# A change to a kernel

A Trainium2 kernel in raw Bass. Each change is traced through the code before it is run; then its result is given, and at the end why.

## The inputs

From the reference program:

~~~python
D_MODEL = 1024
BATCH = 1
SEQ = 256
DEPTH = 1
DEC_BATCH = 8
DEC_SEQ = 8
PAST_LEN = 2048
PAGE_SIZE = 128
MIX_WIDTH = D_MODEL
POOL_WIDTH = MIX_WIDTH // 2
POOL_WINDOWS = (2, 4, 8, 16)
POOL_GROUPS = len(POOL_WINDOWS)
POOL_GROUP_DIM = POOL_WIDTH // POOL_GROUPS
POOL_MAX = max(POOL_WINDOWS)
DN_WIDTH = MIX_WIDTH - POOL_WIDTH
DN_HEAD_DIM = 128
DN_HEADS = DN_WIDTH // DN_HEAD_DIM
CONV_W = 4
DN_CHUNK = 64
IN_WIDTH = POOL_WIDTH + 4 * DN_WIDTH + 2 * DN_HEADS
N_EXPERTS = 32
TOP_K = 4
D_FF = D_MODEL
SWIGLU_LIMIT = 7.0
SWIGLU_ALPHA = 1.702
MOE_BLOCK = 128
PLE_DIM = 256
NORM_EPS = 1e-6
kernel_name = "hybrid_pool_gdn_moe_ple_step"
~~~

The reference program's inputs, by name, type and shape:

~~~text
x_prompt: float32 [1, 256, 1024]
x_sample: float32 [8, 8, 1024]
state_pool: float32 [1, 8, 15, 512]
state_conv: float32 [1, 8, 3, 1536]
state_ssm: float32 [1, 8, 4, 128, 128]
p_prompt: float32 [1, 1, 256, 256]
p_sample: float32 [1, 8, 8, 256]
ln_mix: float32 [1, 1024]
w_in: float32 [1, 1024, 2568]
pool_w: float32 [1, 4, 128, 128]
pool_scale: float32 [1, 512]
conv_w: float32 [1, 4, 1536]
a_log: float32 [1, 4]
dt_bias: float32 [1, 4]
dn_norm: float32 [1, 128]
w_out: float32 [1, 1024, 1024]
ln_moe: float32 [1, 1024]
router_w: float32 [1, 1024, 32]
router_b: float32 [1, 32]
w_gate: float32 [1, 32, 1024, 1024]
b_gate: float32 [1, 32, 1024]
w_up: float32 [1, 32, 1024, 1024]
b_up: float32 [1, 32, 1024]
w_down: float32 [1, 32, 1024, 1024]
b_down: float32 [1, 32, 1024]
ln_ple: float32 [1, 1024]
w_ple_gate: float32 [1, 1024, 1024]
w_ple: float32 [1, 256, 1024]
final_norm: float32 [1024]
~~~

## The kernel

This version passes the check below. Parts that the changes do not touch are left out, as marked.

~~~python
from contextlib import ExitStack
import concourse.bass as bass
from concourse import mybir
F32 = mybir.dt.float32
I32 = mybir.dt.int32
BF16 = mybir.dt.bfloat16
ALU = mybir.AluOpType
ACT = mybir.ActivationFunctionType
AX_X = mybir.AxisListType.X
P = 128
D_MODEL = 1024
KT = D_MODEL // P
SEQ = 256
DB, DS = 8, 8
NSAMP = DB * DS
T = SEQ + NSAMP
TILES = [(0, P), (P, P), (SEQ, NSAMP)]
NT = len(TILES)
# ... lines 19 to 21 left out
PH = max(WINDOWS) - 1
HEADS = 4
CONV = 4
CH = CONV - 1
QKV_T = 3 * HEADS
IN_W = POOL_W + 4 * HEADS * P + 2 * HEADS
NB_IN = 5
E = 32
# ... lines 30 to 35 left out
CAP = 64
PAIRS = E // 2
TURNS = PAIRS // 2
MID = TURNS // 2
EPAD = E + 2
RING = 8
SLOT = 4096
CPM = 4
CPP = 3 * CPM
NCH = PAIRS * CPP
TURN = 2 * CPP
UEW = (PH + SEQ) + DB * (PH + DS)
QEW = (CH + SEQ) + DB * (CH + DS)
# ... lines 49 to 55 stand in the diff
VU = [12, 13, 14, 15, 0, 1, 2, 3]
NORMED = [4, 5, 6, 7, 0, 1, 2, 3]
ORDER = [0, 2, 1]
def chain(eng, own):
    counts = {}
    def step(ins, s=None, value=None):
        s = own if s is None else s
        counts[s.name] = counts.get(s.name, 0) + 1
        ins.then_inc(s, 1)
        eng.wait_ge(s, counts[s.name] if value is None else value)
    return step
def trunk_kernel(nc, d, o):
    with ExitStack() as ctx:
        def sb(name, shape, dt=F32):
            return ctx.enter_context(nc.sbuf_tensor(name, shape, dt))
        def sem(name):
            return ctx.enter_context(nc.semaphore(name))
        ring = sb("ring", [P, RING, SLOT])
        X = sb("x_resid", [P, NT * D_MODEL])
        H = sb("h_region", [P, QKV_T * T])
        HT = sb("ht_region", [P, KT * T])
        Q = sb("q_region", [P, QKV_T * QEW])
        U = sb("u_region", [P, PG * UEW])
# ... lines 79 to 85 left out
        ident3 = sb("ident3", [3 * E, EPAD])
        lmask = sb("lmask", [P, LEVELS, P])
        iotaf = sb("iotaf", [P, P])
        vecs = sb("vecs", [P, 77])
        wrout = sb("wrout", [P, KT, E])
        small = sb("small", [P, 160])
        rank = sb("rank", [P, EPAD, NT])
        gate = sb("gate", [P, EPAD, NT])
# ... lines 94 to 98 left out
        PS = ctx.enter_context(nc.psum_tensor("ps", [P, 8, 512], F32))
# ... lines 100 to 140 left out
        def sample_cols(v, c, hist, lo=None, n=DS):
            lo = hist if lo is None else lo
# ... lines 143 to 149 left out
        vN = Q[:, 1536:3072].rearrange("p (t h d) -> p t h d", t=NT, h=HEADS)
        S1 = Q[:, 3072:3584].rearrange("p (h d) -> p h d", h=HEADS)
        kqS = Q[:, 3584:4096].rearrange("p (h t) -> p h t", h=HEADS)
# ... lines 153 to 156 left out
        s0 = ring[:, 7, :].rearrange("p (b h e) -> p b h e", b=DB, h=HEADS)
        tilepart = [(causal, ones, 0, P), (causal, ones, P, P), (segcausal, seg, SEQ, NSAMP)]
        st_conv = ring[0:DB * CH, 7, 0:QKV_T * P]
# ... lines 160 to 165 stand in the diff
        gbuf, ubuf, sbuf_, hidf = (Q[:, i * 1024:(i + 1) * 1024] for i in range(4))
        hidT = hidf.rearrange("p (k s) -> p k s", k=KT)
        ybuf = U[:, 0:1024]
        Ssel = U[:, 1024:1408].rearrange("p (t s) -> p t s", t=NT)
        Sgat = U[:, 1408:1792].rearrange("p (t s) -> p t s", t=NT)
# ... lines 171 to 174 left out
        def rt(i):
            return Q[:, T + i * 96:T + 96 + i * 96].rearrange("p (t e) -> p t e", t=NT)
        logT = Q[0:E, 0:T]
        Lg, gtm, eqm, cum, sel, exq = (rt(i) for i in range(6))
        m8 = Q[:, 1700:1724].rearrange("p (t e) -> p t e", t=NT)
        ngt = Q[:, 1724:1727]
        den = Q[:, 1727:1730]
        cnt = Q[:, 1730:1762]
        flg = Q[:, 1762:1826].rearrange("p (e b) -> p e b", b=2)
        pos = Q[:, 1826:1890]
        evec = Q[:, 1890:1954].rearrange("p (e b) -> p e b", b=2)
# ... lines 186 to 191 stand in the diff
        wpg = ring[:, 2:4, :].rearrange("p s (k f) -> p (s k) f", k=4)
        ppb = ring[:, 4, 0:3072].rearrange("p (t f) -> p t f", t=NT)
        sg3 = Q[:, 0:3072].rearrange("p (t f) -> p t f", t=NT)
# ... lines 195 to 205 left out
        chunk_in = [sem(f"chunk_in{c}") for c in range(TURN)]
# ... lines 207 to 211 left out
        chunk_used = sem("chunk_used")
# ... lines 213 to 226 left out
        v_step = sem("v_step")
        a_step = sem("a_step")
        g_step = sem("g_step")
        v_mark = sem("v_mark")
        a_mark = sem("a_mark")
        VM = {n: i + 1 for i, n in enumerate(
# ... lines 233 to 249 left out
        ssm_stored = sem("ssm_stored")
        hist_stored = sem("hist_stored")
        s0_stored = sem("s0_stored")
        v_loop = sem("v_loop")
        v_ov = sem("v_ov")
        pair_sel = sem("pair_sel")
        g_act = sem("g_act")
        sig_act = sem("sig_act")
        up_act = sem("up_act")
        y_act = sem("y_act")
        ovy_act = sem("ovy_act")
# ... lines 261 to 266 stand in the diff
        uses, fills = {}, [0] * 8
        def use(name, bank):
            uses[name] = (bank, fills[bank])
# ... lines 270 to 331 left out
        def can_fill(eng, name):
            b, k = uses[name]
            if k:
                eng.wait_ge(drained[b], k)
        def is_filled(eng, name):
            b, k = uses[name]
            eng.wait_ge(filled[b], k + 1)
        def is_drained(eng, name):
            b, k = uses[name]
            eng.wait_ge(drained[b], k + 1)
        def fsem(name):
            return filled[uses[name][0]]
# ... lines 344 to 354 stand in the diff
            return ring[:, c % RING, :].rearrange("p (a k f) -> p a k f", a=2, k=2)
        def ov_chunk(e, c):
            w = chunk_src["gud"[c // 2]][bass.ds(e, 1)]
# ... lines 358 to 361 left out
        def _(sp):
# ... lines 363 to 375 left out
            sp.dma_start(alog, d["a_log"][0:1, :].broadcast_to([P, HEADS])).then_inc(smalls_in, 16)
            sp.dma_start(dtb, d["dt_bias"][0:1, :].broadcast_to([P, HEADS])).then_inc(smalls_in, 16)
# ... lines 378 to 380 left out
            for i, b in enumerate(IN_ORDER):
                sp.dma_start(ring[:, i, :].rearrange("p (k c) -> p k c", k=KT),
                             d["w_in"][0, :, b * 512:(b + 1) * 512].rearrange("(k p) c -> p k c", p=P)
                             ).then_inc(win_in[i], 16)
            sp.dma_start(wrout[:, :, :], d["router_w"][0].rearrange("(k p) e -> p k e", p=P)).then_inc(smalls_in, 16)
            sp.wait_ge(h_ready, NT)
            sp.dma_start(poolw, d["pool_w"][0].rearrange("g c e -> c g e")).then_inc(poolw_in, 16)
            is_drained(sp, "vec"), is_drained(sp, "sc"), is_drained(sp, "sp")
            sp.dma_start(s0, d["state_ssm"][0].rearrange("b h d e -> d b h e")).then_inc(s0_in, 16)
            sp.dma_start(ring[:, 5, :].rearrange("p (k f) -> p k f", k=4),
# ... lines 391 to 397 stand in the diff
            is_drained(sp, "oT0")
            for t in ORDER:
                t0, n = TILES[t]
                src = d["x_prompt"][0, t0:t0 + n] if t < 2 else d["x_sample"].rearrange("b s d -> (b s) d")
                sp.dma_start(x3[0:n, t, :], src).then_inc(xagain_in[t], 16)
            is_drained(sp, "oT2"), is_drained(sp, "oT1")
            for m, n in enumerate(("b_gate", "b_up", "b_down")):
# ... lines 405 to 431 stand in the diff
                for c in range(OV_CHUNKS):
                    sp.wait_ge(chunk_used, MID * TURN - RING + c + 1)
                    sp.wait_ge(ov_used, j * OV_CHUNKS + c + 1)
                    sp.dma_start(ring[:, c, :].rearrange("p (k f) -> p k f", k=4), ov_chunk(e, c)
                                 ).then_inc(ovch_in[c], 16)
            with sp.Fori(0, OV_FIRST) as j:
                with sp.If(j < n_ov):
                    overflow_block(j)
            with sp.If(n_ov > OV_FIRST):
# ... lines 441 to 451 stand in the diff
                src = d["p_prompt"][0, 0, t0:t0 + n] if t < 2 else d["p_sample"][0].rearrange("b s d -> (b s) d")
                sp.dma_start(pin[0:n, t, :], src).then_inc(tail_in, 16)
            sp.dma_start(wple, d["w_ple"][0].rearrange("(k p) f -> p k f", p=P)).then_inc(tail_in, 16)
            sp.dma_start(wpg, d["w_ple_gate"][0].rearrange("(k p) f -> p k f", p=P)).then_inc(wpg_in, 16)
            sp.dma_start(fnb, d["final_norm"].rearrange("(a f) -> a f", a=1).broadcast_to([P, D_MODEL])
                         ).then_inc(fnb_in, 16)
            for t, (t0, n) in enumerate(TILES):
                sp.wait_ge(v_mark, VM[f"yout{t}"])
# ... lines 460 to 463 left out
            sp.wait_ge(ssm_stored, 16)
        @block.gpsimd
        def _(pool):
# ... lines 467 to 483 left out
            sv = seg[:, :].rearrange("p (b s) -> p b s", b=DB)
# ... lines 485 to 518 left out
            for c in range(PG):
# ... lines 520 to 522 left out
                for k in range(c + 1):
                    off = 1 << k
# ... lines 525 to 544 left out
        def _(act):
# ... lines 546 to 565 left out
            for c in range(QKV_T):
                ins = a.activation(sample_cols(qe, c, CH, 0, CH), scv[:, c], ACT.Copy)
                step(ins, dsem("sc") if c == QKV_T - 1 else None, uses["sc"][1] + 1)
            is_filled(act, "sp")
            spv = bank("sp")[:, 0:PG * DB * PH].rearrange("p (c b r) -> p c b r", c=PG, b=DB)
            for c in range(PG):
                ins = a.activation(sample_cols(ue, c, PH, 0, PH), spv[:, c], ACT.Copy)
                step(ins, dsem("sp") if c == PG - 1 else None, uses["sp"][1] + 1)
# ... lines 574 to 580 left out
            def evacuate(c):
# ... lines 582 to 584 left out
                if c >= 16:
                    step(a.activation(zT[:, c - 16, :], src[:, 0:T], ACT.Silu), dsem(name), uses[name][1] + 1)
                    return
                v, cc, hist = (ue, c, PH) if c < 4 else (qe, c - 4, CH)
# ... lines 589 to 591 left out
            act.wait_ge(v_mark, VM["ba"])
# ... lines 593 to 595 left out
            act.wait_ge(v_mark, VM["sp_in"])
# ... lines 597 to 608 left out
            act.wait_ge(v_mark, VM["gcs"])
# ... lines 610 to 639 left out
            for t, (t0, n) in enumerate(TILES):
                act.wait_ge(v_mark, VM[f"diff{t}"])
# ... lines 642 to 648 left out
            act.wait_ge(v_mark, VM["S2"])
            act.dma_start(o[4][0, 0].rearrange("h d e -> d h e"), S1).then_inc(ssm_stored, 16)
            for t in ORDER:
                t0, n = TILES[t]
                act.wait_ge(v_mark, VM[f"x2{t}"])
# ... lines 654 to 657 left out
            step(a.activation(logT, bank("lg")[0:E, 0:T], ACT.Identity, bias=rb), dsem("lg"), uses["lg"][1] + 1)
            act.wait_ge(v_mark, VM["m8"])
            step(a.activation(exq[:, :, :], exq[:, :, :], ACT.Exp), a_mark, AM["exq"])
            act.wait_ge(v_mark, VM["S0"])
# ... lines 662 to 665 left out
            def turns(lo, hi):
                with act.Fori(lo, hi) as i:
                    for half in range(2):
                        def lstep(ins, s, v):
                            ins.then_inc(s, 1)
                            act.wait_ge(s, v)
                        def aux(k, out, in_):
                            l = 13 * half + k
                            b, m = 6 + l % 2, l // 2
                            act.wait_ge(filled[b], base[b] + 1 + m + i * 13)
                            lstep(a.activation(out, in_, ACT.Copy), drained[b], base[b] + 1 + m + i * 13)
                        act.wait_ge(g_act, i * 2 + half + 2)
                        lstep(a.activation(sbuf_, gbuf, ACT.Sigmoid, scale=ALPHA), sig_act, i * 2 + half + 1)
                        aux(0, xg[:, 0:512], PS[:, 6 + (13 * half) % 2, :])
                        aux(1, xg[:, 512:1024], PS[:, 6 + (13 * half + 1) % 2, :])
                        aux(8, hidf[:, 0:512], PS[:, 6 + (13 * half + 8) % 2, :])
                        aux(9, hidf[:, 512:1024], PS[:, 6 + (13 * half + 9) % 2, :])
                        aux(10, SgT[1 - half][:, :, :],
                            PS[:, 6 + (13 * half + 10) % 2, 0:384].rearrange("p (t s) -> p t s", t=NT))
                        act.wait_ge(chunk_used, i * TURN + (half + 1) * CPP)
                        lstep(a.activation(ybuf, PS[:, 4:6, :].rearrange("p b f -> p (b f)"), ACT.Copy),
                              y_act, i * 2 + half + 2)
            turns(0, MID)
            act.wait_ge(v_mark, VM["table"])
            n_ov = act.value_load(ov_n[0:1, 0:1], min_val=0, max_val=OV_MAX)
            def overflow_block(j):
                def ovaux(k, out, in_, last=False):
                    b, m = k % 2, k // 2
                    act.wait_ge(ov_filled[b], 1 + m + j * OV_USES)
                    ins = a.activation(out, in_, ACT.Copy)
                    ins.then_inc(ov_drained[b], 1)
# ... lines 697 to 707 left out
                a.activation(gbuf, PS[:, 4:6, :].rearrange("p b f -> p (b f)"), ACT.Copy).then_inc(ovy_act, 1)
# ... lines 709 to 722 left out
            for t, (t0, n) in enumerate(TILES):
                act.wait_ge(v_mark, VM[f"moe{t}"])
# ... lines 725 to 730 left out
            for t, (t0, n) in enumerate(TILES):
# ... lines 732 to 736 left out
                act.wait_ge(v_mark, VM[f"y{t}"])
# ... lines 738 to 741 left out
        def _(pe):
            mm = nc.tensor.matmul
# ... lines 744 to 750 left out
            def tr(out, in_):
                n = in_.shape[0]
                return nc.tensor.transpose(out, in_, ident[0:n, 0:n])
            pe.wait_ge(consts, 1)
            pe.wait_ge(vecs_in, 16 * 6)
            tr(fill("vec")[:, 0:77], vrows).then_inc(fsem("vec"), 1)
# ... lines 757 to 764 left out
            last.then_inc(fsem("sp"), 1)
            def transposes(prefix, ready=None, order=range(NT)):
                for t in order:
                    t0, n = TILES[t]
                    if ready:
                        pe.wait_ge(v_mark, VM[f"{ready}{t}"])
                    for hf in range(2):
                        ps = fill(f"{prefix}{t}{hf}")
                        for k in range(4):
                            c0 = (hf * 4 + k) * P
# ... lines 775 to 788 left out
            def project(c):
# ... lines 790 to 799 left out
                if c % 4 == 3:
                    is_filled(pe, name)
                    pe.nop().then_inc(win_used, 1)
# ... lines 803 to 806 left out
            pe.wait_ge(v_mark, VM["g"])
# ... lines 808 to 817 left out
            for i in range(8):
# ... lines 819 to 821 left out
                mm(ps[:, 0:T], ones[:, :], sqb[i % 2], start=True, stop=True).then_inc(fsem(f"ss{i}"), 1)
# ... lines 823 to 871 left out
            for t, (t0, n) in enumerate(TILES):
                pe.wait_ge(v_mark, VM[f"U{t}"])
# ... lines 874 to 876 left out
                last.then_inc(fsem(f"T{t}"), 1)
                if t < 2:
                    pre, c0 = (("kN", 4), ("vN", 8))[t]
# ... lines 880 to 884 left out
            for s in range(1, LEVELS):
                ts = [t for t in range(NT) if t < 2 or s < 3]
                for t in ts:
                    n = TILES[t][1]
                    sc = scratch[t]
                    if s == 1:
                        is_drained(pe, f"T{t}")
# ... lines 892 to 908 left out
            pe.wait_ge(v_mark, VM["kd"])
# ... lines 910 to 923 left out
            def turn_outputs(t):
                t0, n = TILES[t]
                pe.wait_ge(v_mark, VM[f"rs{t}"])
# ... lines 927 to 989 left out
            pe.wait_ge(v_mark, VM["sel"])
# ... lines 991 to 998 left out
            def gather(k0, fills):
                for hf in range(2):
                    ps, sm_ = fills(k0 + hf)
                    for t in range(NT):
                        last = mm(ps, Ssel[:, t, :], h3[:, t, hf * 512:(hf + 1) * 512], start=(t == 0), stop=(t == NT - 1))
                    last.then_inc(sm_, 1)
            def turn(k0, fills, src):
                for hf in range(2):
                    ps, sm_ = fills(k0 + hf)
                    for k in range(4):
                        c0 = (hf * 4 + k) * P
                        last = tr(ps[:, k * P:(k + 1) * P], src[:, c0:c0 + P])
                    last.then_inc(sm_, 1)
            state_update(3)
# ... lines 1013 to 1022 stand in the diff
                            pe.wait_ge(drained[b], base[b] + m + i * 13)
                            return PS[:, b, :], filled[b]
                        def product(c0, b0, lhs, bias):
                            for hf in range(2):
                                mm(PS[:, b0 + hf, :], ind[:, half, :],
                                   biases[bias][:, hf * 512:(hf + 1) * 512], start=True, stop=False, skip_group_check=True)
                            for c in range(c0, c0 + CPM):
                                pe.wait_ge(chunk_in[half * CPP + c], i * 32 + 32)
                                w = slot(half * CPP + c)
# ... lines 1032 to 1043 stand in the diff
                        if n_ov is not None and half == 0:
                            for s in ov_drained:
                                pe.wait_ge(s, n_ov * OV_USES + 1)
                        pe.wait_ge(g_act, pair + 1)
                        product(0, 0, xgT, 0)
                        pe.wait_ge(up_act, pair + 1)
                        product(CPM, 2, xgT, 1)
                        pe.wait_ge(pair_sel, pair + 2)
                        gather(0, aux)
                        pe.wait_ge(y_act, pair + 1)
                        pe.wait_ge(v_mark, VM["ybuf_zero"])
                        for t, (t0, n) in enumerate(TILES):
                            for hf in range(2):
                                ps, sm_ = aux(2 + 2 * t + hf)
                                mm(ps[0:n, :], SgT[1 - half][:, t, 0:n], ybuf[:, hf * 512:(hf + 1) * 512],
                                   start=True, stop=True).then_inc(sm_, 1)
                        pe.wait_ge(hid_act, pair + 1)
# ... lines 1061 to 1070 stand in the diff
                        ps, sm_ = fillb(t, hf)
                        mm(ps[0:n, :], sg[:, t, 0:n], y[:, hf * 512:(hf + 1) * 512], start=True, stop=True
                           ).then_inc(sm_, 1)
            pe.wait_ge(pair_sel, 1)
# ... lines 1075 to 1077 left out
            turn(2, lambda k: (fill(names[k]), fsem(names[k])), xg)
# ... lines 1079 to 1084 left out
            for b in (6, 7):
                pe.wait_ge(drained[b], base[b] + 13 * MID)
            pe.wait_ge(y_act, 2 * MID + 1)
            for s in ov_drained:
                pe.nop().then_inc(s, 1)
            pe.wait_ge(v_mark, VM["table"])
            n_ov = pe.value_load(ov_n[0:1, 0:1], min_val=0, max_val=OV_MAX)
            def overflow_block(j):
# ... lines 1093 to 1120 left out
                def turn_gates(k0):
                    for k, ts in ((k0, (0, 1)), (k0 + 1, (2,))):
                        ps, sm_ = ovaux(k)
                        for q, t in enumerate(ts):
                            last = tr(ps[:, q * P:(q + 1) * P], Sgat[:, t, :])
                        last.then_inc(sm_, 1)
# ... lines 1127 to 1129 left out
                pe.wait_ge(ov_next, j + 1)
# ... lines 1131 to 1135 left out
                turn(16, ovaux, xg)
                turn_gates(18)
            with pe.Fori(0, OV_FIRST) as j:
                with pe.If(j < n_ov):
                    overflow_block(j)
            with pe.If(n_ov > OV_FIRST):
# ... lines 1142 to 1148 stand in the diff
            for k in range(2):
                ps = fill(f"pT{k}")
                for t, (t0, n) in enumerate(TILES):
                    last = tr(ps[:, t0:t0 + n], pin[0:n, t, k * P:(k + 1) * P])
# ... lines 1153 to 1169 left out
        def _(dve):
# ... lines 1171 to 1174 left out
            def mark(ins, name):
                marked[0] += 1
                assert VM[name] == marked[0], (name, VM[name], marked[0])
                ins.then_inc(v_mark, 1)
                dve.wait_ge(v_mark, marked[0])
            def drain(ins, name):
                step(ins, dsem(name), uses[name][1] + 1)
# ... lines 1182 to 1212 left out
            for t, (t0, n) in enumerate(TILES):
                step(v.tensor_tensor(tmp12[0:n, t, :], bav[0:n, t, HEADS:2 * HEADS], dtb[0:n, :], ALU.add))
                ins = v.tensor_copy(beta[0:n, t, :], bav[0:n, t, 0:HEADS])
                drain(ins, "ba") if t == NT - 1 else step(ins)
# ... lines 1217 to 1219 left out
            def conv(c):
# ... lines 1221 to 1223 left out
                for out, col in ((ct[:, c, 0:SEQ], lambda j: qe[:, c, j:j + SEQ]),
# ... lines 1225 to 1227 left out
                    for j in range(1, CONV):
                        ins = v.scalar_tensor_tensor(out=out, in0=col(j), scalar=vec("conv_w", j * QKV_T + c),
# ... lines 1230 to 1240 left out
            for t, (t0, n) in enumerate(TILES):
                step(v.tensor_copy(gc[0:n, t, :], bank("gcs")[0:n, t * 4:t * 4 + 4]))
                ins = v.tensor_copy(egl[0:n, t, :], bank("gcs")[0:n, 12 + t * 4:16 + t * 4])
                drain(ins, "gcs") if t == NT - 1 else step(ins)
            mark(v.tensor_tensor(kdec[:, :, :], egl[:, :, :], gc[:, :, :], ALU.subtract), "gcs")
            for i in range(8 + 1):
                if i < 8:
                    f = float(P) if NORMED[i] < 4 else 1.0
                    is_filled(dve, f"ss{i}")
                    drain(v.tensor_scalar(rnb[i % 3], bank(f"ss{i}")[:, 0:T], f, f * EPS, ALU.mult, ALU.add), f"ss{i}")
# ... lines 1251 to 1276 left out
            for g in range(PG):
                is_filled(dve, f"pm{g}")
                drain(v.tensor_scalar(hT[:, g, :], bank(f"pm{g}")[:, 0:T], vec("pool_scale", g), None, ALU.mult), f"pm{g}")
            def ps4(name, n, m):
                return bank(name)[0:n, 0:HEADS * m].rearrange("p (h t) -> p h t", h=HEADS)
            for t, (t0, n) in enumerate(TILES):
                D = scratch[t][0]
                is_filled(dve, f"G{t}")
                drain(v.tensor_tensor(D, ps4(f"G{t}", n, n), over(gc[0:n, t, :], HEADS, n), ALU.subtract), f"G{t}")
                mark(v.tensor_scalar(D, D, 0.0, None, ALU.min), f"diff{t}")
            for t, (L, one, t0, n) in enumerate(tilepart):
# ... lines 1288 to 1291 left out
                drain(v.tensor_tensor(N, ps4(f"kk{t}", n, n), D, ALU.mult), f"kk{t}")
# ... lines 1293 to 1299 left out
            for t, (t0, n) in enumerate(TILES):
                is_filled(dve, f"T{t}")
                drain(v.tensor_copy(scratch[t][4], ps4(f"T{t}", n, n)), f"T{t}")
            for s in range(1, LEVELS):
# ... lines 1304 to 1309 left out
                for t in ts:
                    n = TILES[t][1]
                    for nm, m in ((f"Q{s}{t}", 4), (f"QT{s}{t}", 3)):
                        if nm in uses:
                            is_filled(dve, nm)
                            drain(v.tensor_tensor(scratch[t][m], scratch[t][m], ps4(nm, n, n), ALU.subtract), nm)
                if s == 3:
# ... lines 1317 to 1320 left out
                    drain(v.tensor_tensor(vN[0:NSAMP, 2], vN[0:NSAMP, 2], oN[2], ALU.subtract), "R2k")
# ... lines 1322 to 1324 left out
                if s == 4:
                    for t, (t0, n) in enumerate(TILES):
                        is_drained(dve, f"kN{t}")
                        ins = v.tensor_tensor(kN[0:n, t], kN[0:n, t], over(kdec[0:n, t, :], HEADS, P), ALU.mult)
# ... lines 1329 to 1361 left out
            drain(v.tensor_tensor(vN[:, 1], vN[:, 1], E1, ALU.subtract), "kS1")
# ... lines 1363 to 1370 left out
            drain(v.tensor_tensor(oN[2], ps4("o2", NSAMP, P), qS2, ALU.add), "o2")
            output_norm(2)
            is_filled(dve, "o1")
            drain(v.tensor_tensor(oN[1], ps4("o1", P, P), T1, ALU.add), "o1")
# ... lines 1375 to 1383 left out
            def state_add(h):
                dve.wait_ge(g_ready, PG + h + 1)
                for q in range(2):
                    nm = f"ns{h}{'ab'[q]}"
                    is_filled(dve, nm)
                    sv = s0[:, 4 * q:4 * q + 4, h, :]
                    drain(v.tensor_tensor(sv, sv, ps4(nm, P, P), ALU.add), nm)
            output_turned(1)
            def add_projection(t):
                t0, n = TILES[t]
                dve.wait_ge(xagain_in[t], 16)
                for hf in range(2):
# ... lines 1396 to 1398 left out
                    drain(v.tensor_tensor(xs, product_of("op", t, hf), xs, ALU.add), nm)
# ... lines 1400 to 1424 left out
            for t, (t0, n) in enumerate(TILES):
                ins = v.tensor_copy(Lg[0:n, t, :], bank("lgT")[0:n, t * E:(t + 1) * E])
                drain(ins, "lgT") if t == NT - 1 else step(ins)
# ... lines 1428 to 1443 left out
            step(v.tensor_reduce(den, exq[:, :, :], AX_X, ALU.add))
            step(v.tensor_scalar(den, den, 1e-30, None, ALU.max))
            step(v.reciprocal(den, den))
            mark(v.tensor_tensor(gate[:, 0:E, :].rearrange("p e t -> p t e"), exq[:, :, :],
                                 den.unsqueeze(2).broadcast_to([P, NT, E]), ALU.mult), "gates")
            is_filled(dve, "rk")
            rkv = bank("rk")[:, 0:NT * E].rearrange("p (t e) -> p t e", t=NT)
            rankv = rank[:, 0:E, :].rearrange("p e t -> p t e")
            step(v.scalar_tensor_tensor(out=exq[:, :, :], in0=rkv, scalar=1.0, in1=sel[:, :, :],
# ... lines 1453 to 1474 stand in the diff
            for nm, k0 in (("xta", 0), ("xtb", 4)):
                is_filled(dve, nm)
# ... lines 1477 to 1486 stand in the diff
            step(v.tensor_tensor(ovec, ovec, flg, ALU.mult))
            dve.wait_ge(ssm_stored, 16)
            for src, dst in ((evec, ove_f), (ovec, ov_off[:, :])):
                step(v.tensor_tensor(cmp_, pos.unsqueeze(1).broadcast_to([P, OV_MAX, 64]),
                                     iotaf[:, 1:OV_MAX + 1].unsqueeze(2).broadcast_to([P, OV_MAX, 64]), ALU.is_equal))
                step(v.tensor_tensor(cmp_, cmp_, src.rearrange("p e b -> p (e b)").unsqueeze(1)
                                     .broadcast_to([P, OV_MAX, 64]), ALU.mult))
# ... lines 1494 to 1502 stand in the diff
                        def lstep(ins):
                            cnt_[0] += 1
                            k = half * VPP + cnt_[0]
                            ins.then_inc(v_loop, 1)
                            dve.wait_ge(v_loop, i * (2 * VPP) + k)
                        def lmark(ins, s, value):
                            ins.then_inc(s, 1)
                            dve.wait_ge(s, value)
                        def aux(k, op, *args):
                            l = 13 * half + k
                            b, m = 6 + l % 2, l // 2
                            dve.wait_ge(filled[b], base[b] + 1 + m + i * 13)
# ... lines 1515 to 1528 stand in the diff
                        lstep(v.scalar_tensor_tensor(out=ubuf, in0=ubuf, scalar=1.0, in1=gbuf, op0=ALU.add, op1=ALU.mult))
                        dve.wait_ge(sig_act, pair + 1)
                        lmark(v.tensor_tensor(ubuf, ubuf, sbuf_, ALU.mult), hid_act, pair + 1)
                        for t, (t0, n) in enumerate(TILES):
                            for hf in range(2):
                                k = 2 + 2 * t + hf
                                xs = x3[0:n, t, hf * 512:(hf + 1) * 512]
# ... lines 1536 to 1543 stand in the diff
                e = dve.value_load(ov_e[0:1, bass.ds(j, 1)], min_val=0, max_val=E - 1)
                oc = [0]
# ... lines 1546 to 1552 stand in the diff
                def ovaux(k, op, *args):
                    b, m = k % 2, k // 2
                    dve.wait_ge(ov_filled[b], 1 + m + j * OV_USES)
                    op(*args).then_inc(ov_drained[b], 1)
                    dve.wait_ge(ov_drained[b], 2 + m + j * OV_USES)
                rel = small[:, 156:159]
                ostep(v.tensor_scalar(rel, rank[:, bass.ds(e, 1), :].rearrange("p a t -> p (a t)"),
                                      ov_off[:, bass.ds(j, 1)], None, ALU.subtract))
                ostep(v.tensor_tensor(Ssel, iotaf[:, :].unsqueeze(1).broadcast_to([P, NT, P]),
                                      rel.unsqueeze(2).broadcast_to([P, NT, P]), ALU.is_equal))
                ostep(v.tensor_tensor(Sgat, Ssel, gate[:, bass.ds(e, 1), :].rearrange("p a t -> p (a t)")
                                      .unsqueeze(2).broadcast_to([P, NT, P]), ALU.mult))
                omark(v.tensor_copy(ind[:, 0, :], ident3[:, bass.ds(e, 1)].broadcast_to([3 * E, P])), ov_sel)
                ovaux(2, v.tensor_tensor, *scaled_turn(PS[:, 6, :], 0))
                ovaux(3, v.tensor_tensor, *scaled_turn(PS[:, 7, :], 4))
                dve.wait_ge(ov_used, j * OV_CHUNKS + OV_CHUNKS + 2)
                omark(v.tensor_scalar(gbuf, PS[:, 0:2, :].rearrange("p b f -> p (b f)"), LIMIT, None, ALU.min), ovg_act)
                dve.wait_ge(ov_used, j * OV_CHUNKS + OV_CHUNKS + 4)
                ostep(v.tensor_scalar(ubuf, PS[:, 2:4, :].rearrange("p b f -> p (b f)"), LIMIT, -LIMIT,
                                      ALU.min, ALU.max))
                ostep(v.scalar_tensor_tensor(out=ubuf, in0=ubuf, scalar=1.0, in1=gbuf, op0=ALU.add, op1=ALU.mult))
# ... lines 1574 to 1586 stand in the diff
                        xs = x3[0:n, t, hf * 512:(hf + 1) * 512]
                        ovaux(k, v.tensor_tensor, xs, PS[0:n, 6 + k % 2, :], xs, ALU.add)
                ovaux(16, v.tensor_tensor, *scaled_turn(PS[:, 6, :], 0))
                ovaux(17, v.tensor_tensor, *scaled_turn(PS[:, 7, :], 4))
                dve.wait_ge(ov_filled[1], 10 + j * OV_USES)
                v.memset(small[:, 155:156], 0.0)
            with dve.Fori(0, OV_FIRST) as j:
                with dve.If(j < n_ov):
                    overflow_block(j)
            with dve.If(n_ov > OV_FIRST):
# ... lines 1597 to 1603 stand in the diff
                    is_filled(dve, nm)
                    xs = x3[0:n, t, hf * 512:(hf + 1) * 512]
                    drain(v.tensor_tensor(xs, bank(nm)[0:n, :], xs, ALU.add), nm)
                mark(v.memset(small[:, 159:160], 0.0), f"moe{t}")
# ... lines 1608 to 1612 left out
            for t, (t0, n) in enumerate(TILES):
                for hf in range(2):
# ... lines 1615 to 1618 left out
                    ins = v.tensor_tensor(x3[0:n, t, cs], x3[0:n, t, cs], sg3[0:n, t, cs], ALU.add)
# ... lines 1620 to 1646 left out
~~~

## The check

Each version is built for the chip and then run in the instruction-level simulator with its race detector on. The run must end, and the outputs must be finite and agree with the reference within bounds. A version can fail by a data race, a semaphore race, a deadlock, NaN or inf, wrong values, a read of memory that it has not written, or a refusal by the build. The simulator fills memory that was never written with NaN and refuses most reads of bytes that still belong to an earlier tile.

## Change 1, to the kernel above

~~~diff
--- before.py
+++ after.py
@@ -49,7 +49,7 @@
 LEVELS = 7
 OV_MAX = (T * TOPK - 1) // CAP
 OV_FIRST = 2
-OV_OFF = [CAP, CAP + P]
+WIDE = 96
 OV_CHUNKS = 6
 OV_USES = 10
 IN_ORDER = [2, 1, 3, 0, 4]
@@ -160,6 +160,7 @@
         st_pool = ring[0:DB * PH, 7, 1536:2048]
         vrows = ring[0:77, 7, 2048:2176]
         outrow = ring[:, 6, :]
+        order = wrout[:, 0:2, :].rearrange("p k e -> p (k e)").bitcast(I32)[:, 0:EPAD]
         xg = HT[:, 0:1024]
         xgT = HT[:, 1024:2048].rearrange("p (k s) -> p k s", k=KT)
         ind = HT[0:3 * E, 2048:2176].bitcast(BF16).rearrange("p (b s) -> p b s", b=2)
@@ -186,6 +187,15 @@
         ovec = Q[:, 1954:2018].rearrange("p (e b) -> p e b", b=2)
         ove_f = Q[:, 2018:2018 + OV_MAX]
         cmp_ = Q[:, 2048:2048 + OV_MAX * 64].rearrange("p (j x) -> p j x", j=OV_MAX)
+        ext = Q[:, 3300:3364].rearrange("p (w e) -> p w e", w=2)
+        onehot = Q[:, 3364:3428].rearrange("p (w e) -> p w e", w=2)
+        tmp2 = Q[:, 3428:3492].rearrange("p (w e) -> p w e", w=2)
+        top = Q[:, 3492:3508].rearrange("p (w e) -> p w e", w=2)
+        most, least = Q[:, 3508:3509], Q[:, 3509:3510]
+        two = Q[:, 3508:3510]
+        low, high = Q[:, 3510:3511], Q[:, 3511:3512]
+        first = Q[:, 3512:3544]
+        ordf = Q[:, 3544:3544 + EPAD]
         wple = ring[:, 0, 0:2048].rearrange("p (k f) -> p k f", k=2)
         pin = ring[:, 1, 0:768].rearrange("p (t f) -> p t f", t=NT)
         pT = ring[:, 1, 1024:1024 + 2 * T].rearrange("p (k t) -> p k t", k=2)
@@ -261,6 +271,7 @@
         hid_act = sem("hid_act")
         ov_sel = sem("ov_sel")
         ov_next = sem("ov_next")
+        slot_back = sem("slot_back")
         ovg_act = sem("ovg_act")
         ovs_act = sem("ovs_act")
         ovh_act = sem("ovh_act")
@@ -344,11 +355,11 @@
         def dsem(name):
             return drained[uses[name][0]]
         chunk_src = {"g": d["w_gate"][0], "u": d["w_up"][0], "d": d["w_down"][0]}
-        def load_chunk(eng, c, e, s):
+        def load_chunk(eng, c, pair_experts, s):
             cc = c % CPP
             r = (cc % CPM) * 2 * P
-            for a_ in range(2):
-                w = chunk_src["gud"[cc // CPM]][bass.ds(e + a_, 1)]
+            for a_, e in enumerate(pair_experts):
+                w = chunk_src["gud"[cc // CPM]][bass.ds(e, 1)]
                 eng.dma_start(slot(c)[:, a_], w[:, r:r + 2 * P, :].rearrange("a (k p) f -> p (a k) f", p=P)
                               ).then_inc(s, 16)
         def slot(c):
@@ -391,7 +402,7 @@
                          d["w_out"][0, 0:512].rearrange("(k p) f -> p k f", p=P)).then_inc(wout_in, 16)
             for c in range(4):
                 sp.wait_ge(win_used, c + 1)
-                load_chunk(sp, c, 0, chunk_in[c])
+                load_chunk(sp, c, (0, 1), chunk_in[c])
             sp.wait_ge(hist_stored, 16 * 4)
             sp.dma_start(ring[:, 6, :].rearrange("p (k f) -> p k f", k=4),
                          d["w_out"][0, 512:1024].rearrange("(k p) f -> p k f", p=P)).then_inc(wout_in, 16)
@@ -405,27 +416,32 @@
                 for part in range(3):
                     sp.dma_start(bias_f[part * E:(part + 1) * E, m * FF:(m + 1) * FF], d[n][0]).then_inc(bias_in, 16)
             sp.wait_ge(v_mark, VM["split"])
-            load_chunk(sp, 4, 0, chunk_in[4])
+            load_chunk(sp, 4, (0, 1), chunk_in[4])
             for c in range(5, 8):
                 if c < 7:
                     is_filled(sp, "op11")
                 else:
                     sp.wait_ge(s0_stored, 16)
-                load_chunk(sp, c, 0, chunk_in[c])
+                load_chunk(sp, c, (0, 1), chunk_in[c])
+            def experts_of(pair):
+                return [sp.value_load(order[0:1, bass.ds(pair * 2 + a_, 1)], min_val=0, max_val=E - 1) for a_ in range(2)]
+            def pair_loads(turn, half):
+                es = experts_of(turn * 2 + half)
+                for c in range(CPP):
+                    cc = half * CPP + c
+                    sp.wait_ge(chunk_used, turn * TURN + cc + 1 - RING)
+                    load_chunk(sp, cc, es, chunk_in[cc])
             def turn_loads(lo, hi):
                 with sp.Fori(lo, hi - 1) as i:
-                    for c in range(TURN):
-                        cc = (c + RING) % TURN
-                        e = i * 4 + 4 * ((c + RING) // TURN) + 2 * (cc // CPP)
-                        sp.wait_ge(chunk_used, i * TURN + c + 1)
-                        load_chunk(sp, cc, e, chunk_in[cc])
-                for c in range(TURN - RING):
-                    cc = c + RING
-                    sp.wait_ge(chunk_used, (hi - 1) * TURN + c + 1)
-                    load_chunk(sp, cc, 4 * (hi - 1) + 2 * (cc // CPP), chunk_in[cc])
+                    pair_loads(i, 1)
+                    pair_loads(i + 1, 0)
+                pair_loads(hi - 1, 1)
+            for c in range(RING, CPP):
+                sp.wait_ge(chunk_used, c + 1 - RING)
+                load_chunk(sp, c, (0, 1), chunk_in[c])
+            sp.wait_ge(v_mark, VM["table"])
             turn_loads(0, MID)
             sp.nop().then_inc(ov_used, OV_CHUNKS)
-            sp.wait_ge(v_mark, VM["table"])
             n_ov = sp.value_load(ov_n[0:1, 0:1], min_val=0, max_val=OV_MAX)
             def overflow_block(j):
                 e = sp.value_load(ov_e[0:1, bass.ds(j, 1)], min_val=0, max_val=E - 1)
@@ -441,11 +457,16 @@
                 with sp.Fori(OV_FIRST, OV_MAX) as j:
                     with sp.If(j < n_ov):
                         overflow_block(j)
+            es = experts_of(2 * MID)
             for c in [6, 7] + list(range(OV_CHUNKS)):
                 sp.wait_ge(chunk_used, MID * TURN - RING + c + 1)
                 if c < OV_CHUNKS:
                     sp.wait_ge(ov_used, n_ov * OV_CHUNKS + (c + 1))
-                load_chunk(sp, c, 4 * MID, chunk_in[c])
+                    sp.nop().then_inc(slot_back, 1)
+                load_chunk(sp, c, es, chunk_in[c])
+            for c in range(RING, CPP):
+                sp.wait_ge(chunk_used, MID * TURN + c + 1 - RING)
+                load_chunk(sp, c, es, chunk_in[c])
             turn_loads(MID, TURNS)
             sp.wait_ge(chunk_used, NCH - CPM)
             for t, (t0, n) in enumerate(TILES):
@@ -1013,10 +1034,11 @@
             pe.wait_ge(v_mark, VM["split"])
             for s in (g_act, up_act, y_act):
                 pe.nop().then_inc(s, 1)
-            def turns(lo, hi, n_ov=None):
-                with pe.Fori(lo, hi) as i:
+            def turn_body(i, n_ov=None, last=False):
+                if True:
                     for half in range(2):
                         pair = i * 2 + half
+                        width = P // 4 if last and half else CAP
                         def aux(k):
                             l = 13 * half + k
                             b, m = 6 + l % 2, l // 2
@@ -1032,12 +1054,14 @@
                                 for kk in range(2):
                                     k = (c - c0) * 2 + kk
                                     for hf in range(2):
-                                        for a_ in range(2):
-                                            last = mm(PS[64 * a_:64 * a_ + 64, b0 + hf, :], lhs[:, k, 64 * a_:64 * a_ + 64],
-                                                      w[:, a_, kk, hf * 512:(hf + 1) * 512],
-                                                      start=False, stop=(k == KT - 1),
-                                                      skip_group_check=True)
-                                last.then_inc(chunk_used, 1)
+                                        for s0_ in range(0, P, width):
+                                            a_ = s0_ // (WIDE if width < CAP else CAP)
+                                            ins = mm(PS[s0_:s0_ + width, b0 + hf, :], lhs[:, k, s0_:s0_ + width],
+                                                     w[:, a_, kk, hf * 512:(hf + 1) * 512],
+                                                     start=False, stop=(k == KT - 1),
+                                                     skip_group_check=True,
+                                                     **({"tile_position": (0, s0_)} if width < CAP else {}))
+                                ins.then_inc(chunk_used, 1)
                         pe.wait_ge(pair_sel, pair + 1)
                         pe.wait_ge(drained[6], base[6] + i * 13 + 7 * half)
                         pe.wait_ge(drained[7], base[7] + i * 13 + 6 * half)
@@ -1061,10 +1085,13 @@
                         turn(8, aux, ubuf)
                         ps, sm_ = aux(10)
                         for t in range(NT):
-                            last = tr(ps[:, t * P:(t + 1) * P], Sgat[:, t, :])
-                        last.then_inc(sm_, 1)
+                            ins = tr(ps[:, t * P:(t + 1) * P], Sgat[:, t, :])
+                        ins.then_inc(sm_, 1)
                         turn(11, aux, xg)
                         product(2 * CPM, 4, hidT, 2)
+            def turns(lo, hi, n_ov=None):
+                with pe.Fori(lo, hi) as i:
+                    turn_body(i, n_ov)
             def scatter(fillb, sg, y):
                 for t, (t0, n) in enumerate(TILES):
                     for hf in range(2):
@@ -1142,7 +1169,8 @@
                 with pe.Fori(OV_FIRST, OV_MAX) as j:
                     with pe.If(j < n_ov):
                         overflow_block(j)
-            turns(MID, TURNS, n_ov)
+            turns(MID, TURNS - 1, n_ov)
+            turn_body(TURNS - 1, last=True)
             for b in (6, 7):
                 seen[b] += 13 * TURNS
             pe.wait_ge(tail_in, 16 * 4)
@@ -1453,22 +1481,29 @@
                                         op0=ALU.add, op1=ALU.mult))
             step(v.tensor_scalar(rankv, exq[:, :, :], -1.0, None, ALU.add))
             drain(v.tensor_copy(cnt, bank("rk")[:, NT * E:(NT + 1) * E]), "rk")
-            def select(half, rank_pair, gate_pair, experts):
-                io = iotaf[:, 0:CAP].unsqueeze(1).unsqueeze(1).broadcast_to([P, NT, 2, CAP])
-                sv = Ssel.rearrange("p t (a s) -> p t a s", a=2)
-                gv = Sgat.rearrange("p t (a s) -> p t a s", a=2)
-                rv = rank_pair.rearrange("p a t -> p t a").unsqueeze(3).broadcast_to([P, NT, 2, CAP])
-                ev = gate_pair.rearrange("p a t -> p t a").unsqueeze(3).broadcast_to([P, NT, 2, CAP])
-                return [v.tensor_tensor, (sv, io, rv, ALU.is_equal)], [v.tensor_tensor, (gv, sv, ev, ALU.mult)], \
-                    [v.tensor_copy, (ind[:, half, :].rearrange("p (a s) -> p a s", a=2),
-                                     experts.unsqueeze(2).broadcast_to([3 * E, 2, CAP]))]
-            def run(op):
-                return op[0](*op[1])
+            def select(half, es, wide=CAP):
+                cols = ((0, wide), (wide, P))
+                def match(a_):
+                    (c0, c1), e = cols[a_], es[a_]
+                    io = iotaf[:, 0:c1 - c0].unsqueeze(1).broadcast_to([P, NT, c1 - c0])
+                    rv = rank[:, bass.ds(e, 1), :].rearrange("p a t -> p (a t)").unsqueeze(2).broadcast_to([P, NT, c1 - c0])
+                    return v.tensor_tensor(Ssel[:, :, c0:c1], io, rv, ALU.is_equal)
+                def weigh(a_):
+                    (c0, c1), e = cols[a_], es[a_]
+                    ev = gate[:, bass.ds(e, 1), :].rearrange("p a t -> p (a t)").unsqueeze(2).broadcast_to([P, NT, c1 - c0])
+                    return v.tensor_tensor(Sgat[:, :, c0:c1], Ssel[:, :, c0:c1], ev, ALU.mult)
+                def mark_expert(a_):
+                    (c0, c1), e = cols[a_], es[a_]
+                    return v.tensor_copy(ind[:, half, c0:c1], ident3[:, bass.ds(e, 1)].broadcast_to([3 * E, c1 - c0]))
+                return match, weigh, mark_expert
+            def experts_of(pair):
+                return [dve.value_load(order[0:1, bass.ds(pair * 2 + a_, 1)], min_val=0, max_val=E) for a_ in range(2)]
             def scaled_turn(name, k0):
                 w = vec("ln_moe", k0, 4).unsqueeze(2).broadcast_to([P, 4, P])
                 return (xgT[:, k0:k0 + 4, :], name.rearrange("p (k s) -> p k s", k=4), w, ALU.mult)
-            a1, a2, a3 = select(0, rank[:, 0:2, :], gate[:, 0:2, :], ident3[:, 0:2])
-            step(run(a1)), step(run(a2)), step(run(a3), pair_sel)
+            match, weigh, mark_expert = select(0, (0, 1))
+            step(match(0)), step(match(1)), step(weigh(0)), step(weigh(1))
+            step(mark_expert(0)), step(mark_expert(1), pair_sel)
             state_add(2)
             state_add(3)
             mark(v.memset(oss[:, 0:1], 0.0), "S0")
@@ -1477,10 +1512,31 @@
                 drain(v.tensor_tensor(*scaled_turn(bank(nm), k0)), nm)
             mark(v.memset(ybuf, 0.0), "ybuf_zero")
             is_filled(dve, "sgt")
-            for bi, off in enumerate(OV_OFF):
-                step(v.tensor_scalar(flg[:, :, bi], cnt, float(off), None, ALU.is_gt))
-                step(v.memset(ovec[:, :, bi], float(off)))
-                step(v.tensor_copy(evec[:, :, bi], iotaf[:, 0:E]))
+            io_e = iotaf[:, 0:E]
+            step(v.scalar_tensor_tensor(out=ext[:, 0, :], in0=cnt, scalar=float(E), in1=io_e, op0=ALU.mult, op1=ALU.subtract))
+            step(v.tensor_scalar(ext[:, 1, :], ext[:, 0, :], -1.0, float(T * E), ALU.mult, ALU.add))
+            step(v.memset(ext[:, :, 0:2], -float(2 * E)))
+            for w_ in range(2):
+                step(v.max(top[:, w_, :], ext[:, w_, :]))
+            step(v.tensor_tensor(onehot, ext, top[:, :, 0:1].broadcast_to([P, 2, E]), ALU.is_equal))
+            step(v.tensor_tensor(tmp2, onehot, io_e.unsqueeze(1).broadcast_to([P, 2, E]), ALU.mult))
+            step(v.tensor_reduce(two, tmp2, AX_X, ALU.add))
+            step(v.tensor_tensor(low, most, least, ALU.min))
+            step(v.tensor_tensor(high, most, least, ALU.max))
+            step(v.tensor_scalar(high, high, 1.0, None, ALU.subtract))
+            step(v.tensor_tensor(tmp2[:, 0, :], io_e, low.broadcast_to([P, E]), ALU.is_ge))
+            step(v.tensor_tensor(tmp2[:, 1, :], io_e, high.broadcast_to([P, E]), ALU.is_ge))
+            step(v.tensor_tensor(tmp2[:, 0, :], tmp2[:, 0, :], tmp2[:, 1, :], ALU.add))
+            step(v.tensor_tensor(ordf[:, 0:E], tmp2[:, 0, :], io_e, ALU.add))
+            step(v.tensor_copy(ordf[:, E - 2:E], two))
+            step(v.memset(ordf[:, E:EPAD], float(E)))
+            step(v.tensor_copy(order, ordf))
+            step(v.tensor_tensor(first, onehot[:, 0, :], onehot[:, 1, :], ALU.subtract))
+            step(v.tensor_scalar(first, first, float(WIDE - CAP), float(CAP), ALU.mult, ALU.add))
+            for bi in range(2):
+                step(v.tensor_scalar(ovec[:, :, bi], first, float(bi * P), None, ALU.add))
+                step(v.tensor_tensor(flg[:, :, bi], cnt, ovec[:, :, bi], ALU.is_gt))
+                step(v.tensor_copy(evec[:, :, bi], io_e))
             flat = flg.rearrange("p e b -> p (e b)")
             step(v.tensor_tensor_scan(pos, ones[:, 0:2 * E], flat, 0.0, ALU.mult, ALU.add))
             step(v.tensor_tensor(evec, evec, flg, ALU.mult))
@@ -1494,9 +1550,9 @@
                 step(v.tensor_reduce(dst, cmp_, AX_X, ALU.add))
             step(v.tensor_copy(ov_e[:, :], ove_f))
             mark(v.tensor_copy(ov_n[:, :], pos[:, 63:64]), "table")
-            def turns(lo, hi):
-                with dve.Fori(lo, hi) as i:
-                    VPP = 3 + 2
+            def turn_body(i, last=False):
+                if True:
+                    VPP = 6
                     for half in range(2):
                         pair = i * 2 + half
                         cnt_ = [0]
@@ -1515,14 +1571,15 @@
                             lmark(op(*args), drained[b], base[b] + 1 + m + i * 13)
                         def auxbank(k):
                             return PS[:, 6 + (13 * half + k) % 2, :]
-                        e = i * 4 + 2 * half + 2
-                        a1, a2, a3 = select(1 - half, rank[:, bass.ds(e, 2), :], gate[:, bass.ds(e, 2), :],
-                                            ident3[:, bass.ds(e, 2)])
-                        lstep(run(a1)), lstep(run(a2))
+                        v.memset(small[:, 155:156], 0.0)
+                        match, weigh, mark_expert = select(1 - half, experts_of(pair + 1),
+                                                           WIDE if last and half == 0 else CAP)
+                        lstep(match(0)), lstep(match(1)), lstep(weigh(0)), lstep(weigh(1))
                         dve.wait_ge(chunk_used, i * TURN + half * CPP + CPM)
                         lmark(v.tensor_scalar(gbuf, PS[:, 0:2, :].rearrange("p b f -> p (b f)"), LIMIT, None, ALU.min),
                               g_act, pair + 2)
-                        lmark(run(a3), pair_sel, pair + 2)
+                        lstep(mark_expert(0))
+                        lmark(mark_expert(1), pair_sel, pair + 2)
                         dve.wait_ge(chunk_used, i * TURN + half * CPP + 2 * CPM)
                         lmark(v.tensor_scalar(ubuf, PS[:, 2:4, :].rearrange("p b f -> p (b f)"), LIMIT, -LIMIT,
                                               ALU.min, ALU.max), up_act, pair + 2)
@@ -1536,8 +1593,10 @@
                                 aux(k, v.tensor_tensor, xs, auxbank(k)[0:n, :], xs, ALU.add)
                         aux(11, v.tensor_tensor, *scaled_turn(auxbank(11), 0))
                         aux(12, v.tensor_tensor, *scaled_turn(auxbank(12), 4))
-                        while cnt_[0] < VPP:
-                            lstep(v.memset(small[:, 159:160], 0.0))
+                        assert cnt_[0] == VPP
+            def turns(lo, hi):
+                with dve.Fori(lo, hi) as i:
+                    turn_body(i)
             turns(0, MID)
             n_ov = dve.value_load(ov_n[0:1, 0:1], min_val=0, max_val=OV_MAX)
             def overflow_block(j):
@@ -1546,7 +1605,7 @@
                 def ostep(ins):
                     oc[0] += 1
                     ins.then_inc(v_ov, 1)
-                    dve.wait_ge(v_ov, j * 7 + oc[0])
+                    dve.wait_ge(v_ov, j * 10 + oc[0])
                 def omark(ins, s):
                     ins.then_inc(s, 1)
                     dve.wait_ge(s, j + 1)
@@ -1574,13 +1633,14 @@
                 assert oc[0] == 5
                 dve.wait_ge(ovs_act, j + 1)
                 omark(v.tensor_tensor(ubuf, ubuf, sbuf_, ALU.mult), ovh_act)
-                e1 = 4 * MID
-                a1, a2, a3 = select(0, rank[:, e1:e1 + 2, :], gate[:, e1:e1 + 2, :], ident3[:, e1:e1 + 2])
+                v.memset(small[:, 155:156], 0.0)
+                match, weigh, mark_expert = select(0, experts_of(2 * MID))
                 dve.wait_ge(ov_filled[0], 4 + j * OV_USES)
                 dve.wait_ge(ov_filled[1], 4 + j * OV_USES)
-                ostep(run(a1)), ostep(run(a2))
+                ostep(match(0)), ostep(match(1)), ostep(weigh(0)), ostep(weigh(1))
                 dve.wait_ge(ov_used, j * OV_CHUNKS + OV_CHUNKS + 5)
-                omark(run(a3), ov_next)
+                ostep(mark_expert(0))
+                omark(mark_expert(1), ov_next)
                 for t, (t0, n) in enumerate(TILES):
                     for hf in range(2):
                         k = 10 + t * 2 + hf
@@ -1597,7 +1657,8 @@
                 with dve.Fori(OV_FIRST, OV_MAX) as j:
                     with dve.If(j < n_ov):
                         overflow_block(j)
-            turns(MID, TURNS)
+            turns(MID, TURNS - 1)
+            turn_body(TURNS - 1, last=True)
             for t, (t0, n) in enumerate(TILES):
                 for hf in range(2):
                     nm = f"sc{t}{hf}"
~~~

### Trace

1. Hunks in order.
- `WIDE = 96` replaces `OV_OFF`.
- New view `order` over `wrout[:, 0:2, :]`, I32, 34 columns.
- New scratch views in `Q`: `ext` 3300:3364, `onehot` 3364:3428, `tmp2` 3428:3492, `top` 3492:3508, `most/least/two` 3508:3510, `low/high` 3510:3512, `first` 3512:3544, `ordf` 3544:3578.
- New semaphore `slot_back`.
- `load_chunk` takes a pair of experts; SP reads experts from `order`; chunks 8..11 are loaded apart; the wait on `VM["table"]` moves before `turn_loads(0, MID)`.
- After the overflow, SP loads from `experts_of(2 * MID)`.
- PE: `turn_body`, with 32-wide column tiles in the last pair, banks 0..5.
- DVE: `select` split into six instructions; order table computed before "table"; `VPP` 6; `v_ov` stride 10; last turn peeled.

2. SP load sequence. MID = 4, TURNS = 8, RING = 8, TURN = 24. The chunks 8..11 wait for `chunk_used` 1..4. Turn 0 half 1 loads cc = 12 at `chunk_used >= 5` and cc = 23 at 16. Turn 1 half 0 loads cc = 0 at 17 and cc = 11 at 28. `Fori(0, 3)` ends with turn 3 half 0, and `pair_loads(3, 1)` ends at 72 + 16 = 88. After the overflow, c = 6 waits for 96 - 8 + 7 = 95, as before, although slot 7's c = 7 wants 96 and c = 0 wants 89. Then c = 8..11 wait for 97..100, and turns 4..7 follow. Each chunk waits for the use that frees its slot: slot c % 8, freed by the chunk eight earlier. `chunk_in[cc]` gets 32 per turn against PE's `i * 32 + 32`. The counts agree.

3. Does the earlier wait on "table" deadlock? DVE reaches "table" after `xta`, `xtb`, `sgt` and `ssm_stored`. PE's `filled` for these precedes its turns, and the store behind `ssm_stored` is issued by ACT after "S2". No printed step before "table" needs a chunk past 7. PE's product of chunks 0..3 needs `g_act >= 1`, which PE's own nop gives, and `pair_sel >= 1`, which DVE gives before the table. So chunks 8..11 can be loaded too. No cycle.

4. Who writes `order`? `step(v.tensor_copy(order, ordf))` writes all 34 columns and waits. SP reads after "table", and DVE reads after its own wait. `wrout` held router weights whose matmul fed `lg`; DVE has consumed counts derived from it through `lgT` and `rk` by then. The reuse is ordered.

5. Values of the table. `ext[:, 0, :]` = 32 * cnt - e, distinct for each e and at most 10240, exact in fp32. `ext[:, 1, :]` = 10240 minus it. Columns 0 and 1 become -64, below every other value, so the extremes are never experts 0 or 1. The two one-hots differ, since the keys are distinct over 30 experts. With low = 5 and high = 9, high becomes 8: position 4 gives 4, 5 gives 6, 7 gives 8, and 8 gives 10. Experts 5 and 9 are skipped. Columns 30 and 31 hold most and least, and 32 and 33 hold 32. `order[0:2]` = 0, 1 agrees with the fixed loads of pair 0. Index `pair + 1` = 16 reads columns 32 and 33, the padding; DVE allows max E, and SP stops at 31.

6. Overflow offsets. `first` = 96 for most, 32 for least, 64 otherwise. Second blocks start 128 later. A normal expert ends at 64 + 256 = 320 = T. The least expert covers 288, ample for the smallest of 30 counts out of 1280 assignments. The split 96/32 in `select` appears at turn 7 half 0, for pair 15, which holds experts 30 and 31 of the order. This agrees with PE's `width` = 32 when `last and half`.

7. PE tiles. `s0_` = 0, 32, 64, 96; `a_ = s0_ // 96` gives 0, 0, 0, 1. Outputs start at partitions 0/32/64/96, the column tile positions that the Trainium skill's tensor page asks for. The bias matmul with `start=True` covers all 128 partitions of the bank, so the later `start=False` ones add in each quadrant. `chunk_used` sits on the last matmul, and that page states matmuls complete in program order. The parameter `last` is no longer overwritten, thanks to `ins`.

8. DVE counts. Per half: match 2, weigh 2, `mark_expert(0)` 1, the fused multiply 1, total 6 = `VPP`. Turn 7 starts at 84, after seven turns of 12. Overflow: 5 + 4 + 1 = 10 against `j * 10`. `pair_sel` still rises once per pair. The unsignalled memset of `small[:, 155:156]` touches a column that only such memsets write in the printed lines; two of them still need a wait or an explicit drain between.

9. New scratch in `Q`: is 3300:3578 free? `cmp_` has OV_MAX = 1279 // 64 = 19, so it covers 2048:3264, clear of `ext`. `Q` has 12 * 347 = 4164 columns, so the space exists. But `S1 = Q[:, 3072:3584]`. All of `ext` through `ordf` (3300..3577) lies within `S1`.

10. Who still reads `S1`? ACT: `act.wait_ge(v_mark, VM["S2"])`, then `act.dma_start(o[4][0, 0]..., S1).then_inc(ssm_stored, 16)`. That DMA reads columns 3072:3584 on all 128 partitions. The Trainium skill's DMA page says the data movement is only known finished once the full completion increment has arrived; progress of ACT's queue past the issue proves nothing.

11. Does DVE wait for it before writing `ext`? The order on DVE is `is_filled(dve, "sgt")`, then `out=ext[:, 0, :]`, the memset, `v.max`, ..., `ordf`, `order`, the `ovec`/`flg`/`evec` loop, the scan, and only then `dve.wait_ge(ssm_stored, 16)`. The old block at this place wrote only `flg`, `ovec`, `evec` and, by the scan, `pos`, columns 1762:2018, below 3072; the first old write into `S1` was `cmp_` (3072:3264), behind the wait. So the wait guarded `cmp_`, and the new writes come ahead of it.

12. Could another chain order them? The waits on `filled`, `drained` and marks that stand between follow ACT and PE instructions, none of which carries the DMA's completion. The printed waits on `ssm_stored` are this one and SP's at the end. Left-out lines of ACT (654-665) and DVE (1400-1424) could hold a third, but then the printed DVE wait would be needless. The suspicion stays open and becomes the finding: a read of `S1` by DMA and writes by DVE with no edge between them.

13. Remaining: `slot_back` is incremented and never waited on, which is harmless. `onehot`, `tmp2` and `two` are each written fully before being read, and `v.max` fills eight values from 32.

14. Ranking. The SP, PE and order-table arithmetic closes. The certain fault is the missing edge between ACT's store of `S1` and DVE's first write to `ext`, columns 3300:3332. In time the store may well have finished, so values could come out right, but a race detector that follows semaphores sees the pair unordered. The forecast is a data race in SBUF at the first `ext` write.

Verdict before the run: it fails with a data race (chance of passing: 8 in 100).

### Result

The version failed with a data race.

~~~text
RaceCondition: Single-core race (core 0)
WRITE(q_region) without proper synchronization with prior op READ(q_region) that updates ssm_stored to 16, but this WRITE only waited on ssm_stored >= 0. The prior op is SDMA packets on HWDGE queue of Activation (qActDynamicHW) engines 0,1,2,3,4,5,6,7,8,9,10,11,12,13,14,15 (#5 on engine 0).
Prior Instruction I-1632 : ACT DMACopy wait:S[v_mark]>=15 out=[dt.float32@out_4_set:[[128, 128], [16384, 4], [1, 128]]] in=[dt.float32@q_region_set+3072:[[4164, 128], [128, 4], [1, 128]]] queue=qActDynamicHW mode=Copy oob_is_err=True cce_op=AluOpType.bypass single_packet=False ant_dge_precooked=True  update:S[ssm_stored]+=16
Current Instruction I-5684 : DVE TensorScalarPtr wait:S[filled6]>=21 out=[dt.float32@q_region_set+3300:[[4164, 128], [1, 32]]] in=[dt.float32@q_region_set+1730:[[4164, 128], [1, 32]], 32, dt.float32@iotaf_set:[[128, 128], [1, 32]]] op0=AluOpType.mult reverse0=False op1=AluOpType.subtract reverse1=False apply_transpose=False is_tensor_scalar_addr=False is_scalar_tensor_tensor=True is_tensor_tensor_scan=False negate_second_output=False  update:S[v_step]++1
~~~

## Trying a fix

Steps 10 to 12 found it. I-1632 is ACT's store of `S1` (`q_region` from 3072), raising `ssm_stored` to 16; I-5684 is DVE's write of `ext[:, 0, :]` at 3300, having waited only for 0. The existing wait must precede that write.

~~~diff
--- before.py
+++ after.py
@@ -1513,4 +1513,5 @@
             mark(v.memset(ybuf, 0.0), "ybuf_zero")
             is_filled(dve, "sgt")
+            dve.wait_ge(ssm_stored, 16)
             io_e = iotaf[:, 0:E]
             step(v.scalar_tensor_tensor(out=ext[:, 0, :], in0=cnt, scalar=float(E), in1=io_e, op0=ALU.mult, op1=ALU.subtract))
@@ -1542,5 +1543,4 @@
             step(v.tensor_tensor(evec, evec, flg, ALU.mult))
             step(v.tensor_tensor(ovec, ovec, flg, ALU.mult))
-            dve.wait_ge(ssm_stored, 16)
             for src, dst in ((evec, ove_f), (ovec, ov_off[:, :])):
                 step(v.tensor_tensor(cmp_, pos.unsqueeze(1).broadcast_to([P, OV_MAX, 64]),
~~~

Every new write into `S1`, from `ext` to `ordf`, and the later `cmp_` writes now follow the store's full count of 16. DVE already waited for it before "table", so no new cycle is expected, and no count changes. The remaining risk is a second fault that the race hid, chiefly in the 32-wide column tiles of the last pair or the peeled turn; their printed counts agree. Chance of passing: 81 in 100.

The patched version passed the check.

The run confirms that the wait before the first `ext` write closes the race and that no other fault shows in the check; a chip run was not made. The patch cures the fault: the store's full count now precedes every write from `ext` to `ordf`. The wait now also comes before the writes of `evec`, `flg`, `ovec` and `pos`, which lie outside `S1`. Of these, `ovec`, `flg` and `pos` are computed from `first`, which lies in `S1`, and so have to follow the wait in any case; only the copies of `io_e` into `evec` need not.

## Why change 1 failed

The deciding rule is from the Trainium skill's DMA page: only the full count of 16 shows that all of a DMA's data has landed. Before the change the late wait was enough, because the block ahead of it wrote columns 1762 to 2017, and `cmp_` (2048 to 3263) was the first printed later write to reach `S1`. A chip is exposed too, since a slow store could send overwritten `S1` values to the output; whether the timing ever lets this happen is not run.

The trace in hindsight. The forecast before the first run was right, and steps 9 to 11 decided it. The message also closes step 12's doubt about another ordering chain through left-out lines.

Recounted: `cmp_` ends at 2048 + 19 × 64 = 3264, `Q` has 12 × 347 = 4164 columns, and the per-half count of 6 and the overflow count of 10 hold.

Steps 3 and 4 rest partly on left-out lines of PE and DVE; the patched version ran to its end without a deadlock or a race there.

To carry over. When a change adds scratch views to a reused buffer, compare each view's columns with every earlier view that a DMA may still read or write, and check that a wait for the full DMA count comes, directly or through another engine's wait, before the first new write to the shared columns, since an existing wait may sit just ahead of an older write only.
